# A change to a kernel

A Trainium2 kernel in raw Bass. Each change is traced through the code before it is run; then its result is given, and at the end why.

## The inputs

From the reference program:

~~~python
D_MODEL = 1024
BATCH = 1
SEQ = 256
DEPTH = 2
DEC_BATCH = 1
DEC_SEQ = 256
PAST_LEN = 128
HEAD_DIM = 64
N_Q_HEADS = 8
N_KV_HEADS = 2
Q_PER_KV = N_Q_HEADS // N_KV_HEADS
ATTN_WIDTH = N_Q_HEADS * HEAD_DIM
KV_WIDTH = N_KV_HEADS * HEAD_DIM
WINDOW = 128
ATTN_BLOCK = 128
KEY_SPAN = ATTN_BLOCK + 2 * WINDOW
ROPE_THETA = 10000.0
SSD_HEADS = 16
SSD_HEAD_DIM = 64
SSD_WIDTH = SSD_HEADS * SSD_HEAD_DIM
SSD_GROUPS = 2
SSD_HEADS_PER_GROUP = SSD_HEADS // SSD_GROUPS
SSD_STATE = 128
SSD_CONV = 5
SSD_CHUNK = 128
XBC_WIDTH = SSD_WIDTH + 2 * SSD_GROUPS * SSD_STATE
MIX_WIDTH = ATTN_WIDTH + SSD_WIDTH
IN_PROJ_WIDTH = ATTN_WIDTH + 2 * KV_WIDTH + SSD_WIDTH + XBC_WIDTH + 2 * SSD_HEADS
D_FF = 2816
FFN_CONV = 3
DEEPNORM_ALPHA = (2 * DEPTH) ** 0.25
DEEPNORM_BETA = (8 * DEPTH) ** -0.25
EPS = 1e-5
MASK_VALUE = -1e30
kernel_name = "hymba_style_bidir_ssd_swa_encoder"
_drawn_inputs = setup_inputs
def setup_inputs(seed: int = 0) -> dict:
    key = jax.random.key(seed)
    ks = jax.random.split(key, 24)
    f32 = jnp.float32
    nrm = lambda k, shape: jax.random.normal(k, shape, dtype=f32)
    dt0 = jnp.exp(jax.random.uniform(ks[9], (DEPTH, 2, SSD_HEADS), dtype=f32,
                                     minval=math.log(1e-3), maxval=math.log(1e-1)))
    return {
        "x_prompt": nrm(ks[0], (BATCH, SEQ, D_MODEL)),
        "x_sample": nrm(ks[1], (DEC_BATCH, DEC_SEQ, D_MODEL)),
        "ln_in_g": 1.0 + 0.02 * nrm(ks[2], (D_MODEL,)),
        "ln_in_b": 0.02 * nrm(ks[3], (D_MODEL,)),
        "w_in": nrm(ks[4], (DEPTH, D_MODEL, IN_PROJ_WIDTH)) * D_MODEL ** -0.5,
        "attn_sink": 0.5 * nrm(ks[5], (DEPTH, N_Q_HEADS)),
        "ssd_conv_w": nrm(ks[6], (DEPTH, SSD_CONV, XBC_WIDTH)) * SSD_CONV ** -0.5,
        "ssd_conv_b": 0.02 * nrm(ks[7], (DEPTH, XBC_WIDTH)),
        "ssd_a_log": jnp.log(jax.random.uniform(ks[8], (DEPTH, 2, SSD_HEADS), dtype=f32, minval=1.0, maxval=16.0)),
        "ssd_dt_bias": dt0 + jnp.log(-jnp.expm1(-dt0)),
        "ssd_d": 1.0 + 0.02 * nrm(ks[10], (DEPTH, SSD_HEADS)),
        "ssd_norm_g": 1.0 + 0.02 * nrm(ks[11], (DEPTH, SSD_WIDTH)),
        "w_out": nrm(ks[12], (DEPTH, MIX_WIDTH, D_MODEL)) * (MIX_WIDTH ** -0.5 * DEEPNORM_BETA),
        "ln1_g": 1.0 + 0.02 * nrm(ks[13], (DEPTH, D_MODEL)),
        "ln1_b": 0.02 * nrm(ks[14], (DEPTH, D_MODEL)),
        "w_up": nrm(ks[15], (DEPTH, D_MODEL, 2 * D_FF)) * D_MODEL ** -0.5,
        "ffn_conv_w": nrm(ks[16], (DEPTH, FFN_CONV, D_FF)) * FFN_CONV ** -0.5,
        "ffn_conv_b": 0.02 * nrm(ks[17], (DEPTH, D_FF)),
        "w_down": nrm(ks[18], (DEPTH, D_FF, D_MODEL)) * (D_FF ** -0.5 * DEEPNORM_BETA),
        "ln2_g": 1.0 + 0.02 * nrm(ks[19], (DEPTH, D_MODEL)),
        "ln2_b": 0.02 * nrm(ks[20], (DEPTH, D_MODEL)),
    }
def setup_inputs(seed=0):
    import zlib
    import numpy as np
    out = dict(_drawn_inputs(seed))
    spreads = {}
    factors = {'attn_sink': 8.0,
     'ssd_conv_b': 4.431,
     'ssd_d': 8.0,
     'ssd_norm_g': 6.741,
     'ffn_conv_b': 8.0}
    for name, (base, spread) in spreads.items():
        noise = np.random.default_rng([zlib.crc32(name.encode()), seed]).standard_normal(out[name].shape)
        drawn = base * np.exp(spread * noise) if base else spread * noise
        out[name] = __import__('jax').numpy.asarray(drawn.astype(out[name].dtype))
    for name, factor in factors.items():
        out[name] = (out[name] * factor).astype(out[name].dtype)
    return out
~~~

## The kernel

This version passes the check below. Parts that the changes do not touch are left out, as marked.

~~~python
from contextlib import ExitStack
import functools
import numpy as np
import concourse.bass as bass
from concourse import mybir
F32 = mybir.dt.float32
F32R = mybir.dt.float32r
ALU = mybir.AluOpType
ACT = mybir.ActivationFunctionType
AX_X = mybir.AxisListType.X
P = 128
DEPTH, D_MODEL, SEQ, NSEQ = 2, 1024, 256, 2
TOK = NSEQ * SEQ
BLK = 128
NBLK = TOK // BLK
HEAD = 64
QPK = 4
SSD_HEADS, SSD_WIDTH, STATE = 16, 1024, 128
HPG = 8
D_FF = 2816
CT = D_MODEL // P
FT = D_FF // P
ALPHA = (2 * DEPTH) ** 0.25
EPS = 1e-5
MASK = -1e30
SCALE = HEAD ** -0.5
U_DT = 0
U_K, U_V, U_Q = 1, 2, 3
U_CONV = 7
N_CONV = 12
U_Z = U_CONV + N_CONV
U_OUT = 27
N_OUT = 12
U_UP = U_OUT + N_OUT
U_DOWN = U_UP + 2 * FT
UNITS = U_DOWN + FT
RING = 5
AHEAD = RING - 1
BY_DMA = range(11, 31)
SILU_POOL = range(1, 4)
SQ = 32
LAST = 3
FINAL = 4
PM = {}
PF = {}
def _columns(table, widths):
    at = 0
    for name, w in widths:
        table[name] = (at, at + w)
        at += w
    return at
PM_W = _columns(PM, [("conv_w", N_CONV * 5), ("conv_b", N_CONV), ("norm_g", CT), ("sink", 8),
                     ("a_log", 32), ("dt_bias", 32), ("d_col", CT)])
PF_W = _columns(PF, [("conv_w", FT * 3), ("conv_b", FT), ("ln1_g", CT), ("ln1_b", CT),
                     ("ln2_g", CT), ("ln2_b", CT)])
CN = {}
CN_W = _columns(CN, [("ident", P), ("eps", 1), ("ln_g", CT), ("ln_b", CT), ("upper", P), ("lower", P), ("after", P),
                     ("before", P), ("cos", SEQ), ("sin", SEQ),
                     ("delta", HPG), ("neg_low", 1), ("is_a", 1), ("is_b", 1), ("a_of", 2), ("b_of", 2), ("cap_fwd", P), ("cap_bwd", P), ("fold", 32)])
PAIRS = [(g, t) for g in range(2) for t in range(NBLK)]
PRODS = [(i, kind) for i in range(len(PAIRS)) for kind in ("fwd", "bwd", "off")]
CN_HEAD = CN["upper"][0]
ATTN = [(t, m) for t in range(NBLK) for m in range(2)]
A0 = 8
AV_AT = {A0 + 6: 0, A0 + 9: 1}
CB_AT = {12: (0, 1), 13: (2,), 15: (3,)}
TOP = float(np.finfo(np.float32).max)
def mixer_schedule():
    steps = []
    for n in range(U_OUT):
# ... lines 71 to 76 left out
        if U_Z <= n < U_OUT - 1:
            steps += [("SW", n - U_Z)]
        if 0 <= i < 8:
            steps += [("AS", i), ("AM", i)]
        if n - 1 - U_CONV in SILU_POOL:
            steps += [("SIL2", n - 1 - U_CONV)]
        if i == 8:
            steps += [("PT", 7), ("SIL2", n - 1 - U_CONV), ("XS", n - 1 - U_CONV)]
        j = n - 2 - U_CONV
        if n in CB_AT:
            steps += [("CB", c) for c in CB_AT[n]]
        if 4 <= j < N_CONV:
            steps += [("T", j)]
# ... lines 90 to 99 left out
        a = n - 19
        if a >= 1:
            steps += [("SF", a), ("SE", 3 * a + 2)]
        if 0 <= i < 8:
            steps += [("AX", i)]
        steps += [("SH" if n >= U_CONV else "S", n + AHEAD)]
        if n in (16, 17):
            steps += [("MV", 1 if n == 16 else 3)]
        steps += [("F", n)]
        if n == 5:
            steps += [("AA", 0), ("AO", 0), ("SM", 0)]
        if U_CONV <= n < U_Z:
            steps += [("F1", n), ("F2", n)]
        if 0 <= i < 8:
            steps += [("AD", i), ("AN", i)]
        if U_CONV <= n < U_Z:
            steps += [("F3", n)]
        if 1 <= i < 7:
            steps += [("PT", i - 1)]
        if 1 <= i < 8 and n - 1 - U_CONV not in SILU_POOL:
            steps += [("SIL2", n - 1 - U_CONV), ("XS", n - 1 - U_CONV)]
        if i == 7:
            steps += [("PT", i - 1)]
        if n == 15:
            steps += [("MV", 0)]
        if n == 18:
            steps += [("SE", 1), ("SF", 0)]
        if U_CONV <= n < U_Z:
            steps += [("SILU", n - U_CONV)]
            if n == 17:
                steps += [("SB", 0), ("SC", 0)]
            if not 0 <= i < 8:
                steps += [("SIL2", n - U_CONV)]
            if n == 18:
                steps += [("SE", 2)]
            if n - U_CONV >= 4 and i >= 8:
                steps += [("XS", n - U_CONV)]
            if n == 16:
                steps += [("MV", 2)]
            if n == U_Z - 1:
                steps += [("SL", n - 1 + AHEAD)]
        if a >= 0:
            if a >= 1:
                steps += [("SD", a - 1)]
            if a < 7:
# ... lines 145 to 173 left out
SCHED = mixer_schedule()
FIRST_BANK = 2
PAIR_BANK = (2, 0, 4, 6)
TP_BANKS = ((2, 3, 0, 1), (4, 5, 6, 7))
NORMS = 2 * DEPTH + 1
def unit_bank(n):
    return FIRST_BANK + n if n < 2 else n % 2
def trunk(nc, x_in, units, pm_d, pf_d, cn_d, gb_d, h_d, y_d):
    ctx = ExitStack()
    with ctx:
        def sb(name, shape, dt=F32):
            return ctx.enter_context(nc.sbuf_tensor(name, shape, dt))
        def sem(name):
            return ctx.enter_context(nc.semaphore(name))
        STEP = 2048
# ... lines 189 to 194 left out
        KB = 1024
        ARENA_KB = 106
# ... lines 197 to 212 left out
        less_sink = sb("less_sink", [P, 2 * QPK])
        def at(name, kb, shape, dtype=F32, start=None):
            return nc.alloc_sbuf_tensor_at(name, shape, dtype, offset=(base if start is None else start) + int(kb * KB))
        hb = at("hb", 0, [P, NBLK, D_MODEL], start=base_h)
        ha = at("ha", 0, [P, NBLK, D_MODEL])
        zs = at("zs", 0, [P, CT, TOK], start=base_h)
        bc = at("bc", 0, [P, 4, TOK])
        ropet = [at("ropet0", 0, [P, TOK]), at("ropet1", 2, [P, TOK])]
        own_w = at("own_w", 8, [P, 2, NBLK, P], F32R)
        off_w = at("off_w", 16, [P, 2, NBLK, P], F32R)
        qk = at("qk", 20, [P, 5, TOK])
        sqr = [at(f"sqr{n}", kb, [P, TOK]) for n, kb in enumerate((20, 22, 24, 26))]
        rms_sum = [at("rms_sum0", 28, [P, TOK]), at("rms_sum1", 30, [P, TOK])]
        rms_hi, rms_lo = at("rms_hi", 20, [P, TOK], F32R), at("rms_lo", 22, [P, TOK], F32R)
        v_tm = at("v_tm", 30, [P, NBLK, P])
        zt = at("zt", 32, [P, TOK])
        sc = [at("sc0", 34, [P, QPK, SEQ]), at("sc1", 38, [P, QPK, SEQ])]
        v_rep = at("v_rep", 0, [P, TOK // SQ, P], start=base_h)
        p_t = at("p_t", 90, [P, 2, SEQ // SQ, QPK, 2, SQ])
        cv = at("cv", 8, [P, 2, TOK], start=base_h)
        xsc = at("xsc", 12, [P, 2, TOK], start=base_h)
        ahi = at("ahi", 42, [P, N_OUT, TOK], F32R)
        alo = at("alo", 66, [P, N_OUT, TOK], F32R)
        xs_tm = at("xs_tm", 50, [P, NBLK, SSD_WIDTH])
        cb = at("cb", 74, [P, 2, 8, P])
        x_d = [at("x_d0", 82, [P, 4, TOK]), at("x_d1", 0, [P, 4, TOK])]
        heads = [at(f"heads{t}", kb, [P, HPG, P], F32R) for t, kb in enumerate((20, 24, 34, 38))]
        sp = at("sp", 90, [P, 8, 128])
        la_sides = at("la_sides", 100, [P, 8 * 64 + 16])
        ln_dt = at("ln_dt", 103, [P, 16, 2, 2, 8])
        own_hi = at("own_hi", 94, [P, TOK], F32R)
        own_z = at("own_z", 96, [P, TOK], F32R)
        off_hi = at("off_hi", 98, [P, 2, P], F32R)
        off_z = at("off_z", 99, [P, 2, P], F32R)
        e_fwd = [at("e_fwd0", 90, [P, HPG, P]), at("e_fwd1", 94, [P, HPG, P])]
        e_bwd = at("e_bwd", 98, [P, HPG, P])
        e_off = [at("e_off0", 28, [P, HPG, P]), at("e_off1", 102, [P, HPG, P])]
        hfm = at("hfm", 94, [P, CT, SEQ])
        gb = at("gb", 94, [P, 2, D_MODEL])
        junk = at("junk", 102, [P, D_MODEL])
        y1 = at("y1", 88, [P, D_MODEL])
        std = at("std", 92, [P, TOK])
        uhi = at("uhi", 0, [P, FT, TOK], F32R)
# ... lines 256 to 259 left out
        ps = ctx.enter_context(nc.psum_tensor("ps", [P, 8, 512], F32))
        def f(view):
            return view.bitcast(F32)
        def cst(name, lo=0, hi=None):
            a, b = CN[name]
            return cn[:, a + lo:(b if hi is None else a + hi)]
        def pmc(name, lo=0, hi=None):
            a, b = PM[name]
            return pm[:, a + lo:(b if hi is None else a + hi)]
        ident = cst("ident")
# ... lines 270 to 276 left out
        dt_copied, dt_abs, dt_exp = sem("dt_copied"), sem("dt_abs"), sem("dt_exp")
# ... lines 278 to 283 left out
        conv_tanh, silu_done = sem("conv_tanh"), sem("silu_done")
        aux_full, t_evac, cb_done = sem("aux_full"), sem("t_evac"), sem("cb_done")
        proj_copied, rope_swapped, rope_done = sem("proj_copied"), sem("rope_swapped"), sem("rope_done")
        v_done, tanh_done, zs_done = sem("v_done"), sem("tanh_done"), sem("zs_done")
        v_spread, tanh_raw = sem("v_spread"), sem("tanh_raw")
# ... lines 289 to 292 left out
        as_const, as_full, as_max = sem("as_const"), sem("as_full"), sem("as_max")
# ... lines 294 to 310 left out
        aux_use, aux_free, aux_counted = {}, [], {}
        def take(use, free, counted, key, releases, counts=True):
            use[key] = len(free)
            free.append(releases)
            if counts:
                counted[key] = len(counted) + 1
# ... lines 317 to 339 left out
        AUX_N = len(aux_counted)
        def aux_bank(key):
            return 6 + aux_use[key] % 2
        def wait_aux_free(eng, L, key):
            n = aux_use[key] - 2
            if n >= 0:
                for s, per, count in aux_free[n]:
                    eng.wait_ge(s, L * per + count)
        def wait_aux_full(eng, L, key):
            eng.wait_ge(aux_full, L * AUX_N + aux_counted[key])
        def unit(L, n):
            return L * UNITS + n
        def by_dma(m):
            return m < DEPTH * UNITS and m % UNITS in BY_DMA
        def splits(m):
            return sum(not by_dma(n) for n in range(m))
        def adds(m):
            return sum(by_dma(n) for n in range(m))
        def wait_split(eng, m):
            if by_dma(m):
                eng.wait_ge(low_added[m % RING], 16 * sum(by_dma(n) and n % RING == m % RING for n in range(m + 1)))
            else:
                eng.wait_ge(unit_split, splits(m + 1))
        def wait_high(eng, idx, s, j):
            eng.wait_ge(ln_hi, (idx * NSEQ + s) * 4 + j + 1)
        def wait_low(eng, idx, s, j):
            if idx == 0 and s == 0:
                eng.wait_ge(entry_low, j + 1)
            elif idx == 0:
                eng.wait_ge(h_low, j + 1)
            elif j < 2:
                eng.wait_ge(h_low, (idx * NSEQ + s) * 2 + j + 1)
            else:
                eng.wait_ge(h_lows, ((idx - 1) * NSEQ + s) * 2 + j - 1)
        def summed(idx, t):
            return idx * NBLK + max(idx - 1, 0) + t + 1 + (1 if idx and t == NBLK - 1 else 0)
        def transposed(s, c):
            return ps[:, TP_BANKS[s][c // 2], (c % 2) * SEQ:(c % 2 + 1) * SEQ]
        def pair_of(x, s, j):
            return x[:, 2 * j:2 * j + 2, token_cols(s)]
        def dt_raw(m):
            return raw[:, m % RING, 0:CT * 32].rearrange("p (c n) -> p c n", n=32)
        def dt_part(w, m, low):
            return w[:, m % RING, :].rearrange("p (c n) -> p c n", n=P)[:, :, 32 * low:32 * low + 32]
        def token_cols(s):
            return slice(s * SEQ, (s + 1) * SEQ)
        def valued(n):
            return ps[:, 4 + n % 4, 0:2 * QPK * SQ].rearrange("p (j t q) -> p j t q", j=QPK, q=SQ)
        def attended(x, n):
            b, a = divmod(n, 4)
            return x[:, 0:QPK, b * SEQ:(b + 1) * SEQ].rearrange("p j (t q) -> p j t q", t=2)[:, :, :, a * SQ:(a + 1) * SQ]
        def norm_columns(idx):
            if idx == 0:
                return cst("ln_g"), cst("ln_b")
            which = "ln1" if idx % 2 else "ln2"
            (g0, g1), (b0, b1) = PF[which + "_g"], PF[which + "_b"]
            return pf[:, g0:g1], pf[:, b0:b1]
        block = ctx.enter_context(nc.Block())
        @block.sync
        def _(sp_eng):
            def load(m):
                if m >= RING:
                    sp_eng.wait_ge(unit_used, m - RING + 1)
                if m % UNITS == U_DT:
                    sp_eng.dma_start(raw[:, m % RING, 0:CT * 32], units[m][:, 0:CT * 32]).then_inc(raw_loaded[m % RING], 16)
                else:
                    sp_eng.dma_start(raw[:, m % RING, :], units[m]).then_inc(raw_loaded[m % RING], 16)
            def load_gb(idx):
                sp_eng.dma_start(gb[:], gb_d[idx].unsqueeze(0).broadcast_to((P, 2, D_MODEL))).then_inc(gb_loaded, 16)
# ... lines 409 to 419 left out
            for L in range(DEPTH):
                for n in range(UNITS):
# ... lines 422 to 433 left out
                    if n == U_CONV + RING:
                        sp_eng.wait_ge(v_done, L + 1)
                        sp_eng.wait_ge(h_spilled, L * 16 + 16)
                        for a in range(P // SQ):
                            for q in range(BLK // SQ):
                                sp_eng.dma_start(v_rep[a * SQ:(a + 1) * SQ, q::BLK // SQ, :],
                                                 v_tm[q * SQ:(q + 1) * SQ, :, :]).then_inc(v_spread, 16)
                    if n == U_DOWN + RING + 1:
                        wait_low(sp_eng, 2 * L + 1, 1, 1)
# ... lines 443 to 453 left out
        def _(pool):
            def lows(idx):
                for s in range(NSEQ):
                    first = idx == 0 and s == 0
                    for j in () if idx == 0 and s else range(4) if first else (2, 3):
                        pool.wait_ge(ln_hi, (idx * NSEQ + s) * 4 + j + 1)
                        nc.gpsimd.tensor_tensor(pair_of(hlo, s, j), hfm[:, 2 * j:2 * j + 2, :], f(pair_of(hhi, s, j)),
                                                ALU.subtract).then_inc(entry_low if first else h_lows, 1)
            nc.gpsimd.memset(avg[:], 1.0 / D_MODEL).then_inc(avg_set, 1)
            for L in range(DEPTH):
                if L:
                    wait_low(pool, 2 * L, 1, 1)
                    wait_low(pool, 2 * L, 1, 3)
                else:
                    pool.wait_ge(x_loaded[1], 16)
                pool.dma_start(pm[:], pm_d[L]).then_inc(pm_loaded, 16)
                pool.dma_start(pf[:], pf_d[L]).then_inc(pf_loaded, 16)
                if L == 0:
                    lows(0)
                    pool.wait_ge(ln_normed, NBLK)
                nc.gpsimd.memset(ln_dt[:, :, :, 1, :], 0.0).then_inc(ln_zeroed, 1)
                nc.gpsimd.memset(la_sides[:, 512:528], 0.0).then_inc(ln_zeroed, 1)
                nc.gpsimd.memset(f(off_w[:]), 0.0).then_inc(off_zeroed, 1)
                pool.wait_ge(pm_loaded, L * 16 + 16)
                for what, i in SCHED:
                    if what in ("S", "SH") and by_dma(unit(L, i - 1)):
                        m = unit(L, i - 1)
                        pool.wait_ge(low_minus, adds(m + 1))
                        pool.dma_start(wlo[:, m % RING, :], units[m], accum_op=ALU.add).then_inc(low_added[m % RING], 16)
                    elif what == "AN":
                        pool.wait_ge(as_den, L * 8 + i + 1)
                        for kt in range(2):
                            keys = sc[i % 2][:, :, kt * P:(kt + 1) * P]
                            nc.gpsimd.tensor_tensor(keys, keys, ast[:, i % 2, 5, :].unsqueeze(2).broadcast_to((P, QPK, P)),
                                                    ALU.mult).then_inc(as_norm, 1)
                    elif what == "SIL2" and i in SILU_POOL:
                        pool.wait_ge(conv_tanh, L * N_CONV + i + 1)
                        pool.wait_ge(silu_done, L * N_CONV + i)
                        nc.gpsimd.tensor_tensor(bc[:, i, :], bc[:, i, :], cv[:, i % 2, :], ALU.mult).then_inc(silu_done, 1)
                    elif what == "XS":
                        if i == 8:
                            pool.wait_ge(cb_done, L * 8 + 8)
                        pool.wait_ge(silu_done, L * N_CONV + i + 1)
                        c = i - 4
                        nc.gpsimd.tensor_tensor(x_d[c // 4][:, c % 4, :], xsc[:, i % 2, :],
                                                pmc("d_col", c, c + 1).broadcast_to((P, TOK)), ALU.mult).then_inc(xd_done, 1)
                    elif what == "MV":
                        if i == 0:
                            pool.wait_ge(cum_done, L + 1)
                            pool.wait_ge(as_full, L * 8 + 8)
                        elif i == 2:
                            pool.wait_ge(pt_done, L * 8 + 7)
                        elif i == 3:
                            pool.wait_ge(pt_done, L * 8 + 8)
                        nc.gpsimd.tensor_tensor(heads[i][:],
                                                cum_a[:, i * P:(i + 1) * P].unsqueeze(1).broadcast_to((P, HPG, P)),
# ... lines 510 to 515 left out
        def _(act):
            A = nc.scalar.activation
            def split(m):
                if m < DEPTH * UNITS:
                    act.wait_ge(raw_loaded[m % RING], (m // RING) * 16 + 16)
                    if m % UNITS == U_DT:
                        A(dt_part(whi, m, 0), dt_raw(m), ACT.Copy).then_inc(unit_hi, 1)
                    else:
                        A(whi[:, m % RING, :], raw[:, m % RING, :], ACT.Copy).then_inc(unit_hi, 1)
                    if by_dma(m):
                        act.wait_ge(unit_hi, m + 1)
                        A(wlo[:, m % RING, :], f(whi[:, m % RING, :]), ACT.Copy, scale=-1.0).then_inc(low_minus, 1)
            def squares(idx, t):
                act.wait_ge(ln_mu, (idx - 1) * NBLK + t + 1)
                A(junk[:], hb[:, t, :], ACT.Square, bias=st[:, t, 1:2], accum_out=st[:, t, 2:3]).then_inc(ln_var, 1)
                act.wait_ge(ln_var, (idx - 1) * NBLK + t + 1)
                A(st[:, t, 3:4], st[:, t, 2:3], ACT.Sqrt, scale=1.0 / D_MODEL, bias=cst("eps")).then_inc(ln_std, 1)
            def root_first(t):
                act.wait_ge(ln_sum, t + 1)
                A(st[:, t, 3:4], st[:, t, 2:3], ACT.Sqrt, bias=cst("eps")).then_inc(ln_std, 1)
            def wide(idx, s, j):
                gam, bet = norm_columns(idx)
# ... lines 538 to 548 left out
            def high(idx, s, j):
                if j % 2:
                    act.wait_ge(fm_odd, (idx * NSEQ + s) * 4 + j + 1)
                else:
                    act.wait_ge(fm_even, (idx * NSEQ + s) * 4 + j + 2)
                A(pair_of(hhi, s, j), hfm[:, 2 * j:2 * j + 2, :], ACT.Copy).then_inc(ln_hi, 1)
            def highs(idx, s):
                wide(idx, s, 1)
                high(idx, s, 0)
                high(idx, s, 1)
                high(idx, s, 2)
                wide(idx, s, 3)
                high(idx, s, 3)
# ... lines 562 to 575 left out
            def root_table():
                A(spare[:], cst("eps"), ACT.Sqrt).then_inc(ln_table, 1)
            act.wait_ge(cn_head, 16)
            root_table()
# ... lines 580 to 590 left out
            act.wait_ge(avg_set, 1)
            A(avg_r[:], avg[:], ACT.Copy).then_inc(as_const, 1)
            for L in range(DEPTH):
                act.wait_ge(pm_loaded, L * 16 + 16)
                for what, i in SCHED:
                    if what in ("S", "SH"):
                        split(unit(L, i))
                    elif what == "E" and i == U_DT:
                        act.wait_ge(unit_used, L * UNITS + i + 1)
                        A(zt[0:64, :], ps[0:64, unit_bank(i), :], ACT.Copy).then_inc(dt_copied, 1)
                    elif what == "E" and U_CONV <= i < U_Z:
                        j = i - U_CONV
                        act.wait_ge(unit_used, L * UNITS + i + 1)
                        if j >= 2:
                            act.wait_ge(silu_done, L * N_CONV + j - 1)
                        elif j == 0:
                            act.wait_ge(h_spilled, L * 16 + 16)
                        A(cv[:, j % 2, :], ps[:, i % 2, :], ACT.Identity, scale=pmc("conv_w", 5 * j + 2, 5 * j + 3),
                          bias=pmc("conv_b", j, j + 1)).then_inc(conv_center, 1)
                    elif what == "E" and i < U_Z:
                        m = i - U_K
                        act.wait_ge(unit_used, L * UNITS + i + 1)
                        if i != U_V:
                            n = 0 if i == U_K else i - U_Q + 1
                            if n >= 2:
                                act.wait_ge(rope_done, L * 5 + n - 1)
                            for q in range(4):
                                A(ropet[n % 2][32 * q:32 * q + 32, :], ps[32 * (q ^ 1):32 * (q ^ 1) + 32, unit_bank(i), :],
                                  ACT.Copy).then_inc(rope_swapped, 1)
                        else:
                            wait_aux_full(act, L, ("DTT", 0))
                        dst = zt[:] if i == U_V else qk[:, 4 if i == U_K else i - U_Q, :]
                        A(dst, ps[:, unit_bank(i), :], ACT.Copy).then_inc(proj_copied, 1)
                    elif what == "E":
                        c = i - U_Z
                        act.wait_ge(unit_used, L * UNITS + i + 1)
                        if c >= 1:
                            act.wait_ge(zs_done, L * CT + c)
                        A(zt[:], ps[:, i % 2, :], ACT.Tanh, scale=0.5).then_inc(tanh_done, 1)
                    elif what == "SILU":
                        act.wait_ge(conv_taps, L * 4 * N_CONV + 4 * i + 4)
                        if i == 0:
                            act.wait_ge(rope_done, L * 5 + 5)
                        if i >= 6:
                            wait_aux_full(act, L, ("T", i - 2))
                            act.wait_ge(xd_done, L * 8 + i - 5)
                        dst = bc[:, i, :] if i < 4 else xsc[:, i % 2, :]
                        if i in SILU_POOL:
                            A(dst, cv[:, i % 2, :], ACT.Tanh, scale=0.5).then_inc(tanh_raw, 1)
                            act.wait_ge(tanh_raw, L * len(SILU_POOL) + i - SILU_POOL[0] + 1)
                            A(dst, dst, ACT.Copy, bias=1.0).then_inc(conv_tanh, 1)
                        else:
                            A(dst, cv[:, i % 2, :], ACT.Tanh, scale=0.5).then_inc(conv_tanh, 1)
                    elif what == "SP":
                        act.wait_ge(dt_abs, L + 1)
                        A(sp[:, 2, :], sp[:, 1, :], ACT.Exp, scale=-1.0).then_inc(dt_exp, 1)
# ... lines 647 to 650 left out
                    elif what == "SM":
                        wait_aux_full(act, L, ("AA", 0))
                        A(own_hi[:], ps[:, aux_bank(("AA", 0)), :], ACT.Copy).then_inc(own_high, 1)
                        wait_aux_full(act, L, ("AO", 0))
                        for d in range(2):
                            rows = slice(d * 64, d * 64 + 64)
                            src = ps[rows, aux_bank(("AO", 0)), :].rearrange("p (a b s) -> p a b s", b=2, s=P)[:, :, d, :]
                            A(off_hi[rows, :, :], src, ACT.Copy).then_inc(off_high, 1)
                    elif what == "T":
                        wait_aux_full(act, L, ("T", i))
                        A(xs_tm[:, :, (i - 4) * P:(i - 3) * P], ps[:, aux_bank(("T", i)), :].rearrange("p (t c) -> p t c", c=P),
                          ACT.Copy, scale=0.5).then_inc(t_evac, 1)
                    elif what == "CB":
                        wait_aux_full(act, L, (what, i))
# ... lines 665 to 669 left out
                    elif what == "VT":
                        wait_aux_full(act, L, ("VT", 0))
                        A(v_tm[:], ps[:, aux_bank(("VT", 0)), :].rearrange("p (t c) -> p t c", c=P),
                          ACT.Copy).then_inc(v_done, 1)
                    elif what == "SE":
                        i, kind = PRODS[i]
# ... lines 676 to 695 left out
                    elif what == "AV":
                        wait_aux_full(act, L, ("AVP", i // 4))
                        A(attended(ahi, i), valued(i), ACT.Copy).then_inc(ah_done, 1)
                    elif what == "SQ":
                        act.wait_ge(gated, L * 8 + (4 if i < 4 else 8))
                        if i >= 4:
                            act.wait_ge(rms_pair, L * 7 + (1 if i < 6 else 2))
                        A(sqr[i % 4][:], zs[:, i, :], ACT.Square).then_inc(rms_sq, 1)
                    elif what == "RS":
                        act.wait_ge(rms_pair, L * 7 + 7)
                        A(rms_hi[:], rms_sum[0][:], ACT.Copy).then_inc(rms_high, 1)
                    elif what == "RMS":
                        act.wait_ge(rms_mm, L + 1)
                        A(std[:], ps[:, aux_bank(("RS", 0)), :], ACT.Sqrt, bias=cst("eps")).then_inc(rms_std, 1)
                    elif what == "RN":
                        act.wait_ge(ssd_normed, L * CT + i + 1)
                        A(ahi[:, QPK + i, :], zs[:, i, :], ACT.Copy).then_inc(sh_done, 1)
                act.wait_ge(pf_loaded, L * 16 + 16)
                layer_norm(2 * L + 1, unit(L, U_UP))
                def glu(k):
# ... lines 716 to 727 left out
                    act.wait_ge(glu_done, L * FT + k + 1)
                    A(uhi[:, k, :], guf[:], ACT.Copy).then_inc(glu_hi, 1)
                for k in range(FT):
                    glu(k)
# ... lines 732 to 741 left out
        def _(pe):
            mm = nc.tensor.matmul
            def three(out, slot, cols, xhi, xlo, start, stop):
                mm(out, whi[:, slot, cols], xhi, start=start, stop=False)
                mm(out, whi[:, slot, cols], xlo, start=False, stop=False)
                return mm(out, wlo[:, slot, cols], xhi, start=False, stop=stop)
            def by_columns(slot, bank, between=None):
                for c in range(CT):
                    if between and c == CT // 2:
                        between()
                    last = three(ps[:, bank, :], slot, slice(c * P, (c + 1) * P), hhi[:, c, :], hlo[:, c, :],
                                 c == 0, c == CT - 1)
                last.then_inc(unit_used, 1)
            def in_reach(a):
                near = P // SQ
                both = [(kb, slice(0, 2)) for kb in range(a, near + a + 1)]
                first = [(kb, slice(0, 1)) for kb in range(a)]
                second = [(kb, slice(1, 2)) for kb in range(near + a + 1, 2 * near)]
                return both + first + second
            def values(L, b):
                pe.wait_ge(v_spread, (L + 1) * 256)
                pe.wait_ge(pt_done, L * 8 + 4 * b + 4)
                wait_aux_free(pe, L, ("AVP", b, "first"))
# ... lines 765 to 778 left out
            def keep_warm(n, bank):
                for _ in range(n):
                    mm(ps[:, bank, 0:P], avg[:], avg[:], start=True, stop=True)
            def part(idx, used, n, s, kind, tiles):
                slot, bank = (used + n) % RING, (FIRST_BANK, FIRST_BANK + 1, 0)[n]
                for c in tiles:
                    x = (hlo if kind == "hi lo" else hhi)[:, c, token_cols(s)]
                    w = (wlo if kind == "lo hi" else whi)[:, slot, c * P:(c + 1) * P]
                    out = ps[:, bank, token_cols(s)]
                    if n == 0 and idx % 2 == 0:
                        out, w = ps[0:64, bank, token_cols(s)], whi[:, slot, c * P:c * P + 64]
                    stop = c == CT - 1 and kind == ("hi lo" if n == 0 and idx % 2 == 0 else "lo hi")
                    last = mm(out, w, x, start=c == 0 and kind == "hi hi", stop=stop, skip_group_check=True)
                    if s and stop:
                        last.then_inc(unit_used, 1)
# ... lines 794 to 878 left out
            def transposes(idx, t):
                s = t // 2
                pe.wait_ge(ln_normed, idx * NBLK + t + 1)
                pe.wait_ge(ln_sum, summed(idx, 2 * s + 1))
                for c in range(CT):
                    last = nc.tensor.transpose(transposed(s, c)[:, (t % 2) * BLK:(t % 2 + 1) * BLK],
                                               hb[:, t, c * P:(c + 1) * P], ident)
                last.then_inc(tp_full, 1)
            def three_rows(bank, slot, xhi, xlo, start, stop):
                t, half = divmod(bank, 2)
                rows, cols = slice(t * BLK, (t + 1) * BLK), slice(half * 512, (half + 1) * 512)
                mm(ps[:, bank, :], xhi[:, rows], whi[:, slot, cols], start=start, stop=False)
                mm(ps[:, bank, :], xlo[:, rows], whi[:, slot, cols], start=False, stop=False)
                return mm(ps[:, bank, :], xhi[:, rows], wlo[:, slot, cols], start=False, stop=stop)
            def by_rows(slot, xhi, xlo, start=False, before=None, banks=range(8), ends=True):
                for b in banks:
                    if before and b in before:
                        pe.wait_ge(*before[b])
                    last = three_rows(b, slot, xhi, xlo, start, False)
                if ends:
                    last.then_inc(unit_used, 1)
# ... lines 900 to 917 left out
            def final_units(units4, used):
                for t in range(NBLK):
                    for half in range(2):
                        for j, (slot, xhi, xlo) in enumerate(units4):
                            if t == 0 and half == 0:
                                wait_split(pe, used + j)
                            last = three_rows(2 * t + half, slot, xhi, xlo, False, j == FINAL - 1)
                        if half or t == NBLK - 1:
                            last.then_inc(acc_done, 1)
# ... lines 927 to 941 left out
            for L in range(DEPTH):
                for what, i in SCHED:
# ... lines 944 to 950 left out
                    elif what == "G" and i < U_OUT:
                        if i < 4:
                            pass
                        elif U_CONV <= i - 2 < U_Z:
                            pe.wait_ge(conv_taps, L * 4 * N_CONV + 4 * (i - 2 - U_CONV) + 4)
                        elif U_K <= i - 2 < U_CONV:
                            pe.wait_ge(proj_copied, L * 6 + i - 2 - U_K + 1)
                        elif i - 2 >= U_Z:
                            pe.wait_ge(zs_done, L * CT + i - 2 - U_Z + 1)
# ... lines 960 to 988 left out
                        pe.wait_ge(al_done, L * 8 + 8)
                        by_rows(unit(L, u) % RING, ahi[:, u - U_OUT, :], alo[:, u - U_OUT, :], u == U_OUT, banks=banks, ends=False)
                    elif what == "DTT":
                        pe.wait_ge(dt_copied, L + 1)
                        for t in range(NBLK):
                            last = mm(ps[:, aux_bank((what, i)), t * 32:(t + 1) * 32],
                                      zt[0:64, t * BLK:(t + 1) * BLK], cst("fold")[0:64, :], start=True, stop=True)
                        last.then_inc(aux_full, 1)
                    elif what == "AA":
                        pe.wait_ge(la_done, L * 2 + 2)
                        pe.wait_ge(ln_done, L + 1)
                        pe.wait_ge(ln_zeroed, L * 2 + 2)
                        wait_aux_free(pe, L, (what, i))
# ... lines 1002 to 1022 left out
                    elif what == "T":
                        pe.wait_ge(silu_done, L * N_CONV + i + 1)
                        wait_aux_free(pe, L, (what, i))
                        src = bc[:, i, :] if i < 4 else xsc[:, i % 2, :]
# ... lines 1027 to 1030 left out
                    elif what == "CB":
                        pe.wait_ge(silu_done, L * N_CONV + 4)
                        wait_aux_free(pe, L, (what, i))
                        b = i // 2
# ... lines 1035 to 1037 left out
                        last.then_inc(aux_full, 1)
                    elif what == "VT":
                        pe.wait_ge(proj_copied, L * 6 + 2)
                        wait_aux_free(pe, L, (what, i))
                        for t in range(NBLK):
                            last = nc.tensor.transpose(ps[:, aux_bank((what, i)), t * BLK:(t + 1) * BLK],
                                                       zt[:, t * BLK:(t + 1) * BLK], ident)
                        last.then_inc(aux_full, 1)
                    elif what == "SB":
                        g, t = PAIRS[i]
                        if i == 0:
                            pe.wait_ge(as_const, 1)
                            pe.wait_ge(own_done, L * 2 + 2)
# ... lines 1051 to 1090 left out
                    elif what == "AS":
# ... lines 1092 to 1096 left out
                        for n in range(2):
                            for g in range(2):
                                rows = slice(g * HEAD, (g + 1) * HEAD)
                                last = mm(ps[:, 2 + g, n * SEQ:(n + 1) * SEQ],
                                          qk[rows, 2 * m + n, t * BLK:(t + 1) * BLK],
                                          qk[rows, 4, (t // 2) * SEQ:(t // 2 + 1) * SEQ], start=True, stop=True,
                                          skip_group_check=True)
                        last.then_inc(as_full, 1)
                    elif what == "RS":
                        wait_aux_free(pe, L, (what, i))
                        pe.wait_ge(rms_high, L + 1)
                        mm(ps[:, aux_bank((what, i)), :], avg_r[:], rms_hi[:], start=True, stop=False)
                        pe.wait_ge(rms_low, L + 1)
                        mm(ps[:, aux_bank((what, i)), :], avg_r[:], rms_lo[:], start=False, stop=True).then_inc(rms_mm, 1)
                first_units(2 * L + 1, unit(L, U_UP))
                for k in range(1, FT):
# ... lines 1113 to 1139 left out
        def _(dve):
            V = nc.vector
            def split(m):
                if m < DEPTH * UNITS and not by_dma(m):
                    dve.wait_ge(unit_hi, m + 1)
                    if m % UNITS == U_DT:
                        V.tensor_tensor(dt_part(whi, m, 1), dt_raw(m), f(dt_part(whi, m, 0)),
                                        ALU.subtract).then_inc(unit_split, 1)
                        return
                    V.tensor_tensor(wlo[:, m % RING, :], raw[:, m % RING, :], f(whi[:, m % RING, :]),
                                    ALU.subtract).then_inc(unit_split, 1)
            def gain(idx, h, i):
                t, row = i % NBLK, i // NBLK
                if i == 0:
                    dve.wait_ge(gb_loaded, idx * 16 + 16)
                if row:
                    dve.wait_ge(affined, idx * 2 * NBLK + t + 1)
                V.tensor_tensor(h[:, t, :], h[:, t, :], gb[:, row, :], ALU.add if row else ALU.mult).then_inc(affined, 1)
            def sums(idx, t):
                dve.wait_ge(acc_done, (idx - 1) * NBLK + t + 1)
                dve.wait_ge(affined, (idx - 1) * 2 * NBLK + NBLK + t + 1)
                h = ha if idx % 2 else hb
                V.scalar_tensor_tensor(out=hb[:, t, :].rearrange("p (b n) -> p b n", b=2),
                                       in0=h[:, t, :].rearrange("p (b n) -> p b n", b=2), scalar=ALPHA,
                                       in1=ps[:, 2 * t:2 * t + 2, :], op0=ALU.mult, op1=ALU.add,
                                       accum_out=st[:, t, 0:1]).then_inc(ln_sum, 1)
                dve.wait_ge(ln_sum, summed(idx, t))
                V.tensor_scalar(st[:, t, 1:2], st[:, t, 0:1], -1.0 / D_MODEL, None, ALU.mult).then_inc(ln_mu, 1)
# ... lines 1168 to 1183 left out
            def moments(t):
                for half in range(2):
                    dve.wait_ge(x_loaded[t], 16)
                    V.bn_stats(moms[:, t, half, :], hb[:, t, half * 512:(half + 1) * 512]).then_inc(ln_half, 1)
                dve.wait_ge(ln_half, 2 * t + 2)
                V.bn_aggr(st[:, t, 1:3], moms[:, t, :, :]).then_inc(ln_sum, 1)
            def normed_first(t):
                rstd(0, t)
                dve.wait_ge(ln_rstd, t + 1)
                if t == 1:
                    for half in range(2):
                        x = hb[:, t, half * 512:(half + 1) * 512]
                        V.tensor_scalar(x, x, st[:, t, 1:2], st[:, t, 3:4], ALU.subtract, ALU.mult).then_inc(
                            ln_normed if half else entry_cols, 1)
                else:
                    V.tensor_scalar(hb[:, t, :], hb[:, t, :], st[:, t, 1:2], st[:, t, 3:4], ALU.subtract,
                                    ALU.mult).then_inc(ln_normed, 1)
            def rstd(idx, t):
                dve.wait_ge(ln_std, idx * NBLK + t + 1)
                V.reciprocal(st[:, t, 3:4], st[:, t, 3:4]).then_inc(ln_rstd, 1)
            def normed(idx, t):
                rstd(idx, t)
                dve.wait_ge(ln_rstd, idx * NBLK + t + 1)
                V.tensor_scalar(hb[:, t, :], hb[:, t, :], st[:, t, 1:2], st[:, t, 3:4], ALU.add, ALU.mult).then_inc(ln_normed, 1)
# ... lines 1208 to 1220 left out
            def low(idx, s, j):
                dve.wait_ge(ln_hi, (idx * NSEQ + s) * 4 + j + 1)
                V.tensor_tensor(pair_of(hlo, s, j), hfm[:, 2 * j:2 * j + 2, :], f(pair_of(hhi, s, j)),
                                ALU.subtract).then_inc(h_low, 1)
# ... lines 1225 to 1266 left out
            def chain(ins):
                count[0] += 1
                ins.then_inc(link, 1)
                dve.wait_ge(link, count[0])
            for L in range(DEPTH):
                dve.wait_ge(pm_loaded, L * 16 + 16)
                chain(V.tensor_scalar(less_sink[:], pmc("sink"), -1.0, None, ALU.mult))
                for what, i in SCHED:
# ... lines 1275 to 1306 left out
                    elif what == "SX":
                        X, AB = sp[:, 0, :], sp[:, 1, :]
# ... lines 1309 to 1338 left out
                    elif what == "SP2":
                        X, E_ = sp[:, 0, :], sp[:, 2, :]
# ... lines 1341 to 1425 left out
                        chain(V.scalar_tensor_tensor(out=other, in0=cst("after" if t % 2 else "before").unsqueeze(1).broadcast_to((P, QPK, P)),
                                                     scalar=MASK / SCALE, in1=other, op0=ALU.mult, op1=ALU.add))
# ... lines 1428 to 1547 left out
    def by_columns(w):
        n = w.shape[1] // P
        return w.reshape(CT, P, n, P).transpose(2, 1, 0, 3).reshape(n, P, D_MODEL)
    def channels(v):
        return v.reshape(-1, P).T
    def by_halves(v):
        return v.reshape(-1, 2, 2, 2, 4).transpose(0, 1, 3, 2, 4).reshape(-1, 32)
    def everywhere(v):
        return np.broadcast_to(v.reshape(1, -1), (P, v.size))
# ... lines 1557 to 1595 left out
def kernel(**inputs):
# ... lines 1597 to 1600 left out
    for name, a in lay_out(**{k: np.asarray(v) for k, v in inputs.items()}).items():
        a = np.ascontiguousarray(a)
        arrays[f"in_{name}"] = a
        args.append(nc.dram_tensor(f"in_{name}", a.shape, mybir.dt.from_np(a.dtype), kind="ExternalInput").ap())
    h_d = nc.dram_tensor("h_kept", (P, NBLK, D_MODEL), F32, kind="Internal").ap()
    y_d = nc.dram_tensor("out_y", (NBLK, P, D_MODEL), F32, kind="ExternalOutput").ap()
# ... lines 1607 to 1611 left out
~~~

## The check

Each version is built for the chip and then run in the instruction-level simulator with its race detector on. The run must end, and the outputs must be finite and agree with the reference within bounds. A version can fail by a data race, a semaphore race, a deadlock, NaN or inf, wrong values, a read of memory that it has not written, or a refusal by the build. The simulator fills memory that was never written with NaN and refuses most reads of bytes that still belong to an earlier tile. The race detector takes semaphore waits and drains, with what follows from them, as order. Queue order serves between TensorE's matmuls and transposes, except in the row-tile case below; on another engine it does not order a compute instruction's write after an earlier compute instruction's read, whatever the distance. It also counts as data races, when nothing orders them, two engines on one PSUM bank and 32-partition quadrant, reads included; two matmuls from different row tiles of one tiling mode into one bank and quadrant; and two Pool instructions in which different Q7 cores both read or both write the same 16 partitions, the cores being counted from each operand's start partition. A wait on an engine's compute instruction covers its earlier compute instructions. Most reads of SBUF or PSUM bytes last written under another tensor's name are refused, padding included.

## Change 1, to the kernel above

~~~diff
--- before.py
+++ after.py
@@ -37,7 +37,7 @@
 RING = 5
 AHEAD = RING - 1
 BY_DMA = range(11, 31)
-SILU_POOL = range(1, 4)
+SILU_POOL = (1, 2, 3, 6, 7)
 SQ = 32
 LAST = 3
 FINAL = 4
@@ -80,6 +80,8 @@
             steps += [("AS", i), ("AM", i)]
         if n - 1 - U_CONV in SILU_POOL:
             steps += [("SIL2", n - 1 - U_CONV)]
+            if n - 1 - U_CONV >= 4:
+                steps += [("XS", n - 1 - U_CONV)]
         if i == 8:
             steps += [("PT", 7), ("SIL2", n - 1 - U_CONV), ("XS", n - 1 - U_CONV)]
         j = n - 2 - U_CONV
@@ -103,8 +105,12 @@
         if 0 <= i < 8:
             steps += [("AX", i)]
         steps += [("SH" if n >= U_CONV else "S", n + AHEAD)]
-        if n in (16, 17):
-            steps += [("MV", 1 if n == 16 else 3)]
+        if n == 7:
+            steps += [("MV", 0)]
+        if n == 8:
+            steps += [("MV", 1)]
+        if n == 16:
+            steps += [("MV", 2)]
         steps += [("F", n)]
         if n == 5:
             steps += [("AA", 0), ("AO", 0), ("SM", 0)]
@@ -114,14 +120,10 @@
             steps += [("AD", i), ("AN", i)]
         if U_CONV <= n < U_Z:
             steps += [("F3", n)]
-        if 1 <= i < 7:
+        if 1 <= i < 8:
             steps += [("PT", i - 1)]
         if 1 <= i < 8 and n - 1 - U_CONV not in SILU_POOL:
             steps += [("SIL2", n - 1 - U_CONV), ("XS", n - 1 - U_CONV)]
-        if i == 7:
-            steps += [("PT", i - 1)]
-        if n == 15:
-            steps += [("MV", 0)]
         if n == 18:
             steps += [("SE", 1), ("SF", 0)]
         if U_CONV <= n < U_Z:
@@ -135,7 +137,7 @@
             if n - U_CONV >= 4 and i >= 8:
                 steps += [("XS", n - U_CONV)]
             if n == 16:
-                steps += [("MV", 2)]
+                steps += [("MV", 3)]
             if n == U_Z - 1:
                 steps += [("SL", n - 1 + AHEAD)]
         if a >= 0:
@@ -225,7 +227,7 @@
         rms_sum = [at("rms_sum0", 28, [P, TOK]), at("rms_sum1", 30, [P, TOK])]
         rms_hi, rms_lo = at("rms_hi", 20, [P, TOK], F32R), at("rms_lo", 22, [P, TOK], F32R)
         v_tm = at("v_tm", 30, [P, NBLK, P])
-        zt = at("zt", 32, [P, TOK])
+        zt, v_fm = at("zt", 28, [P, TOK]), at("v_fm", 24, [P, TOK])
         sc = [at("sc0", 34, [P, QPK, SEQ]), at("sc1", 38, [P, QPK, SEQ])]
         v_rep = at("v_rep", 0, [P, TOK // SQ, P], start=base_h)
         p_t = at("p_t", 90, [P, 2, SEQ // SQ, QPK, 2, SQ])
@@ -236,7 +238,7 @@
         xs_tm = at("xs_tm", 50, [P, NBLK, SSD_WIDTH])
         cb = at("cb", 74, [P, 2, 8, P])
         x_d = [at("x_d0", 82, [P, 4, TOK]), at("x_d1", 0, [P, 4, TOK])]
-        heads = [at(f"heads{t}", kb, [P, HPG, P], F32R) for t, kb in enumerate((20, 24, 34, 38))]
+        heads = [at(f"heads{t}", kb, [P, HPG, P], F32R) for t, kb in enumerate((12, 30, 34, 38))]
         sp = at("sp", 90, [P, 8, 128])
         la_sides = at("la_sides", 100, [P, 8 * 64 + 16])
         ln_dt = at("ln_dt", 103, [P, 16, 2, 2, 8])
@@ -246,7 +248,7 @@
         off_z = at("off_z", 99, [P, 2, P], F32R)
         e_fwd = [at("e_fwd0", 90, [P, HPG, P]), at("e_fwd1", 94, [P, HPG, P])]
         e_bwd = at("e_bwd", 98, [P, HPG, P])
-        e_off = [at("e_off0", 28, [P, HPG, P]), at("e_off1", 102, [P, HPG, P])]
+        e_off = [at("e_off0", 20, [P, HPG, P]), at("e_off1", 102, [P, HPG, P])]
         hfm = at("hfm", 94, [P, CT, SEQ])
         gb = at("gb", 94, [P, 2, D_MODEL])
         junk = at("junk", 102, [P, D_MODEL])
@@ -489,7 +491,8 @@
                     elif what == "SIL2" and i in SILU_POOL:
                         pool.wait_ge(conv_tanh, L * N_CONV + i + 1)
                         pool.wait_ge(silu_done, L * N_CONV + i)
-                        nc.gpsimd.tensor_tensor(bc[:, i, :], bc[:, i, :], cv[:, i % 2, :], ALU.mult).then_inc(silu_done, 1)
+                        x = bc[:, i, :] if i < 4 else xsc[:, i % 2, :]
+                        nc.gpsimd.tensor_tensor(x, x, cv[:, i % 2, :], ALU.mult).then_inc(silu_done, 1)
                     elif what == "XS":
                         if i == 8:
                             pool.wait_ge(cb_done, L * 8 + 8)
@@ -500,7 +503,8 @@
                     elif what == "MV":
                         if i == 0:
                             pool.wait_ge(cum_done, L + 1)
-                            pool.wait_ge(as_full, L * 8 + 8)
+                        elif i == 1:
+                            pool.wait_ge(v_spread, (L + 1) * 256)
                         elif i == 2:
                             pool.wait_ge(pt_done, L * 8 + 7)
                         elif i == 3:
@@ -619,7 +623,7 @@
                                   ACT.Copy).then_inc(rope_swapped, 1)
                         else:
                             wait_aux_full(act, L, ("DTT", 0))
-                        dst = zt[:] if i == U_V else qk[:, 4 if i == U_K else i - U_Q, :]
+                        dst = v_fm[:] if i == U_V else qk[:, 4 if i == U_K else i - U_Q, :]
                         A(dst, ps[:, unit_bank(i), :], ACT.Copy).then_inc(proj_copied, 1)
                     elif what == "E":
                         c = i - U_Z
@@ -637,7 +641,7 @@
                         dst = bc[:, i, :] if i < 4 else xsc[:, i % 2, :]
                         if i in SILU_POOL:
                             A(dst, cv[:, i % 2, :], ACT.Tanh, scale=0.5).then_inc(tanh_raw, 1)
-                            act.wait_ge(tanh_raw, L * len(SILU_POOL) + i - SILU_POOL[0] + 1)
+                            act.wait_ge(tanh_raw, L * len(SILU_POOL) + SILU_POOL.index(i) + 1)
                             A(dst, dst, ACT.Copy, bias=1.0).then_inc(conv_tanh, 1)
                         else:
                             A(dst, cv[:, i % 2, :], ACT.Tanh, scale=0.5).then_inc(conv_tanh, 1)
@@ -1041,7 +1045,7 @@
                         wait_aux_free(pe, L, (what, i))
                         for t in range(NBLK):
                             last = nc.tensor.transpose(ps[:, aux_bank((what, i)), t * BLK:(t + 1) * BLK],
-                                                       zt[:, t * BLK:(t + 1) * BLK], ident)
+                                                       v_fm[:, t * BLK:(t + 1) * BLK], ident)
                         last.then_inc(aux_full, 1)
                     elif what == "SB":
                         g, t = PAIRS[i]
~~~

### Trace

1. The hunks, in order.
 - `SILU_POOL` becomes (1, 2, 3, 6, 7). Schedule: XS joins the Pool SIL2 for units 4 and up.
 - MV 0 moves to n=7, MV 1 to n=8, MV 2 to n=16 before F and MV 3 to n=16 later. PT 6 joins the common PT line.
 - Arena: `zt` goes from 32 to 28 KiB. New `v_fm` is at 24. `heads` go from (20, 24, 34, 38) to (12, 30, 34, 38). `e_off0` goes from 28 to 20.
 - Pool SIL2 picks `bc` or `xsc`. MV 0 loses `as_full`. MV 1 gains a `v_spread` wait.
 - ACT copies V into `v_fm`. The `tanh_raw` count uses `SILU_POOL.index(i)`. The VT transposes read `v_fm`.

2. `SILU_POOL` and `tanh_raw`. For i = 1, 2, 3, 6, 7 the increments are 1..5 per layer and the waits are L*5 + 1, 2, 3, 4, 5, so layer 1 begins at 6. `len` is 5. The counts agree.

3. Pool SIL2 for 6: i%2 = 0, so it multiplies `xsc[:, 0, :]` by `cv[:, 0, :]`. It waits `conv_tanh` L*12+7 and `silu_done` L*12+6. XS 6 then waits `silu_done` L*12+7, raised by the instruction just before it on Pool. Both operands are SBUF fp32, legal on Pool. ACT's tanh for 6 into `xsc[:, 0, :]` waits for the T 4 transposes and for `xd_done` L*8+1, which frees the slot. ACT also adds the 1.0 for Pool units. Is `cv[:, 0, :]` refilled too early? Unit 8's centre tap waits `silu_done` L*12+7, which is SIL2 6. Closed. The DVE branch for SIL2 is left out; its ordering of unit 8 behind 7 cannot be read.

4. MV order. The old order was MV 0 (n=15), 1, 2 (n=16), 3 (n=17). The new order is 0 (7), 1 (8), 2, 3 (16), so any counted semaphore keeps its meaning. PT 7 stands at the head of n=16 and PT 6 at n=15, ahead of MV 3 and MV 2, which wait `pt_done` 8 and 7.

5. Can MV 1's `v_spread` wait hang Pool? The sync engine issues the spreading at its own n=12. Load 12 waits `unit_used` 8, so units 0..7 suffice. MV 1 stands in n=8, and the first Pool low-add after it is for unit 11, needed later. `v_done` comes from VT, on ACT. No cycle appears in the printed lines. MV 0 waits `cum_done`, whose producer is left out, though AA and AO stand at n=5.

6. `heads` bytes, each 8*128*4 = 4096.
 - heads0 covers 12 to 16 KiB, between `own_w` (8 to 12) and `off_w` (16 to 20). It also lies under `ha[:, 3, :]`; the reload of `ha` is left out.
 - heads1 covers 30 to 34: `v_tm` (30 to 32) and the old `zt` place. All 256 `v_spread` counts mean that every DMA has finished reading `v_tm`; the Trainium skill's DMA page makes the full count the sign of completion. heads1 is covered against it.

7. `v_fm` covers 24 to 26, which is `qk[:, 2, :]` (20 + 2*2). Q unit 5 writes it. The VT transposes must be done by then; ACT's VT step waits for them, and its place in the schedule is left out.

8. `e_off0` at 20 to 24 lies under `sqr0` and `sqr1`, which SQ writes after `gated` L*8+4. `zt` at 28 to 30 lies under `rms_sum0`. The places of SQ and of the sums are in left-out schedule lines, so neither overlap can be decided.

9. `zt` at 28 to 30 against the other views. `qk` starts at 20 with five rows of 2 KiB, so `qk[:, 4, :]` is 28 to 30: exactly the same bytes. Before the change `zt` stood at 32, clear of `qk`. Row 4 is K: `dst = v_fm[:] if i == U_V else qk[:, 4 if i == U_K else i - U_Q, :]`.

10. The accesses there at the start of a layer.
 - E 0, ACT: `A(zt[0:64, :], ps[0:64, unit_bank(i), :], ACT.Copy).then_inc(dt_copied, 1)`.
 - DTT, PE: waits `dt_copied` L+1 and reads `zt[0:64, t * BLK:(t + 1) * BLK]` for t = 0..3.
 - E 1, ACT: four copies into `ropet[0]`, then the copy into `qk[:, 4, :]`.
 Does anything hold E 1 behind DTT? Its printed waits are `unit_used` L*UNITS+2 and, for n >= 2 only, `rope_done`; K has n = 0. The wait for DTT, `wait_aux_full(act, L, ("DTT", 0))`, is in the `else` branch, taken only for U_V = 2. It guarded the V copy when V went into `zt`. V now goes to `v_fm`, and the overwrite of these bytes has moved to K, which has no such wait.

11. Could `unit_used` L*UNITS+2 cover DTT? Only if K's last matmul followed DTT on PE. `part` handles n = 0, 1, 2 in banks (2, 3, 0), which are `unit_bank` of DT, K and V. For even idx its n = 0 output is the narrow DT one. These three are the opening group, whose body is left out; DTT is a separate branch of the SCHED loop, needing ACT's copy of unit 0. That grouping puts K's increment before DTT, so the wait says nothing about DTT.

12. Other routes to an order. ACT's splits wait `raw_loaded`, whose loads wait for early `unit_used` counts: unit 6 needs `unit_used` 2, again before DTT. ACT's SP waits `dt_abs`, downstream of DTT, but would have to stand before E 1. ACT's queue order does not cover DTT's read on PE; the overview page of the Trainium skill calls the engines parallel, ordered only through semaphores.

13. Consequence. PE may read `zt[0:64]` while ACT writes K over it. A late DTT would also read bytes last written under the name `qk`. Both come from one missing order: PE read against ACT write, 64 partitions, 2 KiB each. The later z tanh writes of `zt` over K come far after the AS matmuls and are not the trouble.

14. Weighing. The SILU counts, the MV order and heads1 hold. The `sqr`, `rms_sum0` and `ha` overlaps rest on left-out lines. The strongest finding is the K copy over `zt`, in layer 0 near its start, with the only DTT wait one unit too late. The places of DTT and E 1 in the schedule are not printed, which leaves some doubt. The forecast is a data race between the DTT matmuls' read of `zt` and ACT's write of `qk[:, 4, :]`.

Verdict before the run: it fails with a data race (chance of passing: 22 in 100).

### Result

The version failed with a data race.

~~~text
RaceCondition: Single-core race (core 0)
WRITE(qk_58) without proper synchronization with prior op READ(zt_68) which is PE instruction #187, but this WRITE is only synchronized with PE instructions through #174.
Prior Instruction I-2809 :  PE Matmult wait:S[dt_copied]>=1 out=[dt.float32@ps_set+3072:[[4096, 128], [1, 32]]] in=[dt.float32@cn_set+1440:[[1472, 64], [1, 32]], dt.float32@zt_68_set:[[512, 64], [1, 128]]] start_tensor_calc=True stop_tensor_calc=True tile_size=(64, 128) tile_position=(0, 0) 
Current Instruction I-931 : ACT Activation out=[dt.float32@qk_58_set+2048:[[2560, 128], [1, 512]]] in=[dt.float32@ps_set+1536:[[4096, 128], [1, 512]], 0, 1, 0] func=ActivationFunctionType.Copy  update:S[proj_copied]++1
~~~

## Trying a fix

Steps 9 to 11 found it. The message's write at `qk_58_set+2048` is row 4 (4 * 512), from bank 3; the read at `zt_68_set` is DTT's t = 0 into bank 6, PE instruction #187, while ACT is ordered only through #174. DT needs bytes whose next writer waits for DTT: `v_fm`, whose V copy already does.

~~~diff
--- before.py
+++ after.py
@@ -602,5 +602,5 @@
                     elif what == "E" and i == U_DT:
                         act.wait_ge(unit_used, L * UNITS + i + 1)
-                        A(zt[0:64, :], ps[0:64, unit_bank(i), :], ACT.Copy).then_inc(dt_copied, 1)
+                        A(v_fm[0:64, :], ps[0:64, unit_bank(i), :], ACT.Copy).then_inc(dt_copied, 1)
                     elif what == "E" and U_CONV <= i < U_Z:
                         j = i - U_CONV
@@ -997,5 +997,5 @@
                         for t in range(NBLK):
                             last = mm(ps[:, aux_bank((what, i)), t * 32:(t + 1) * 32],
-                                      zt[0:64, t * BLK:(t + 1) * BLK], cst("fold")[0:64, :], start=True, stop=True)
+                                      v_fm[0:64, t * BLK:(t + 1) * BLK], cst("fold")[0:64, :], start=True, stop=True)
                         last.then_inc(aux_full, 1)
                     elif what == "AA":
~~~

K's copy at 28 KiB no longer meets DT's bytes at 24 KiB, and V's copy over them follows `wait_aux_full(act, L, ("DTT", 0))`. No count, wait or space total changes. Row 2 of `qk` is next written by unit 5, which likely follows VT. Hidden faults remain possible there, or where `e_off0` meets `sqr0` and `sqr1` and `zt` meets `rms_sum0`; their order rests on left-out lines. Passing is more likely than not. Chance of passing: 70 in 100.

The patched version failed with a data race.

~~~text
RaceCondition: Single-core race (core 0)
WRITE(sqr0_59) without proper synchronization with prior op READ(e_off0_96) which is PE instruction #1141, but this WRITE is only synchronized with PE instructions through #1138.
Prior Instruction I-3917 :  PE Matmult out=[dt.float32@ps_set+3072:[[4096, 64], [1, 128]]] in=[dt.float32@e_off0_96_set:[[1024, 128], [1, 128]], dt.float32@xs_tm_78_set+3584:[[4096, 128], [1, 64]]] start_tensor_calc=False stop_tensor_calc=True tile_size=(128, 64) tile_position=(0, 0) 
Current Instruction I-1324 : ACT Activation wait:S[gated]>=4 out=[dt.float32@sqr0_59_set:[[512, 128], [1, 512]]] in=[dt.float32@zs_52_set:[[4096, 128], [1, 512]], 0, 1, 0] func=ActivationFunctionType.Square  update:S[rms_sq]++1
~~~

### A second try, on top of the first

The first fault is gone: neither `qk` nor `v_fm` is named, and one it hid now shows, the overlap of step 8. ACT's write of `sqr0` (SQ 0, after `gated` 4) meets PE instruction #1141, a read of `e_off0`; ACT is ordered only through #1138. Change 1 moved `e_off0` from 28 to 20 KiB, where `sqr0` and `sqr1` lie. Before it, they lay over heads0 and the sums over `e_off0`, while `zt` lay clear at 32; now `zt` also meets `rms_sum0`. The RMS views can follow their old neighbours: sums to `e_off0` (20, 22), `sqr2` and `sqr3` to heads1 (30, 32), `sqr0` and `sqr1` to the unused 24 and 26, `rms_hi` and `rms_lo` over these. Waiting for `gated` 8 at SQ 0 could deadlock if SQ 0 precedes ACT's last SE in the left-out schedule.

~~~diff
--- before.py
+++ after.py
@@ -224,7 +224,7 @@
         off_w = at("off_w", 16, [P, 2, NBLK, P], F32R)
         qk = at("qk", 20, [P, 5, TOK])
-        sqr = [at(f"sqr{n}", kb, [P, TOK]) for n, kb in enumerate((20, 22, 24, 26))]
-        rms_sum = [at("rms_sum0", 28, [P, TOK]), at("rms_sum1", 30, [P, TOK])]
-        rms_hi, rms_lo = at("rms_hi", 20, [P, TOK], F32R), at("rms_lo", 22, [P, TOK], F32R)
+        sqr = [at(f"sqr{n}", kb, [P, TOK]) for n, kb in enumerate((24, 26, 30, 32))]
+        rms_sum = [at("rms_sum0", 20, [P, TOK]), at("rms_sum1", 22, [P, TOK])]
+        rms_hi, rms_lo = at("rms_hi", 24, [P, TOK], F32R), at("rms_lo", 26, [P, TOK], F32R)
         v_tm = at("v_tm", 30, [P, NBLK, P])
         zt, v_fm = at("zt", 28, [P, TOK]), at("v_fm", 24, [P, TOK])
~~~

Every overlap of the RMS views now repeats one of the passing kernel: sums over `e_off0`, `sqr2` and `sqr3` over heads1, `rms_hi` and `rms_lo` over `sqr0` and `sqr1`. `zt` at 28 to 30 KiB meets none of them, and no wait or count changes. The remaining risk is heads0 under `ha[:, 3, :]`, whose reload is left out and likely late, and any view in the left-out arena lines. Passing is likely. Chance of passing: 83 in 100.

The patched version passed the check.

The run confirms both cures on the simulator; the patched version was not run on a chip. No wait is added and the whole change stays. "the unused 24 and 26" is false: `v_fm` and `qk[:, 3, :]` used them earlier. "Every overlap ... repeats one" is false too: `sqr0` over `v_fm` and `sqr2` over `v_tm` are new. The schedule steps that place these new pairs are in left-out lines.

## Why change 1 failed

The first rule, that two engines are not ordered until a semaphore orders them, is in the Trainium skill's architecture overview; the check takes drains as order too. In the first kernel `zt` lay at 32, off `qk`, and the V copy into it had the DTT wait. A chip would be harmed too: K could replace the raw dt before DTT reads it. This was not run on a chip.

The second fault falls under the same rule, applied to a partial count. SQ 0's wait for `gated` covers only the reads that are ordered before its fourth increment, and by the message PE's read of `e_off0` is not among them; the lines that raise `gated` are left out. Until the change, `sqr0` and `sqr1` lay over `heads[0]`, at 20 to 24, and that pair passed with the same wait. `e_off0` lay under the sums, which also passed. Moving `e_off0` to 20 paired it with a writer that waits for too little. The patched version puts the sums back over `e_off0` and leaves the wait as it was.

The trace in hindsight. Steps 9 and 10 decided the first fault: the byte overlap with K's row, and the DTT wait found only in the V branch.

Step 5 is false in "the first Pool low-add after it is for unit 11". In n=8 the step ("SH", 12) stands before ("MV", 1) and already brings the low-add of unit 11; the first after MV 1 is unit 12, from n=9.

Steps 11 and 12 inferred PE's order from left-out lines; "only synchronized with PE instructions through #174" settles that doubt. Step 8 named the overlap of `e_off0` with `sqr0` and left it undecided; the run of the first try shows that it raced. The patched version passes with `heads[0]` still under `ha[:, 3, :]`.

To carry over. When a buffer is moved onto bytes of another view, list every writer of that view row by row and check that the first one after the buffer's use is ordered behind the buffer's last reader, by its own wait or through a chain of others. Check the other direction too: the buffer's first write must be ordered behind the view's last access before it. A wait left in the branch of a later writer does not protect the new first one, and a wait for a partial count does not by itself protect a reader that is not ordered before that count.
